# A change to a kernel

A Trainium2 kernel in Tile. Each change is traced through the code before it is run; then its result is given, and at the end why.

## The inputs

From the reference program:

~~~python
D_MODEL = 2048
BATCH = 1
SEQ = 512
DEPTH = 1
N_MIXERS = 4
PLE_DIM = 256
EPS = 1e-6
BLOCK = 128
SWA_HEADS = 32
SWA_KV_HEADS = 4
SWA_HEAD_DIM = 64
SWA_GROUP = SWA_HEADS // SWA_KV_HEADS
SWA_WIDTH = SWA_HEADS * SWA_HEAD_DIM
SWA_KV_WIDTH = SWA_KV_HEADS * SWA_HEAD_DIM
WINDOW = 128
REL_BUCKETS = 32
REL_MAX_DIST = 128
CONV_WIDTH = D_MODEL
CONV_TAPS = 3
SSM_WIDTH = D_MODEL
SSM_GROUP = 16
SSM_STATE = 64
SSM_GROUPS = SSM_WIDTH // SSM_GROUP
DT_MIN = 1e-3
DT_MAX = 1e-1
FOX_HEADS = 32
FOX_HEAD_DIM = 64
FOX_WIDTH = FOX_HEADS * FOX_HEAD_DIM
kernel_name = 'hybrid_swa_conv_s5_fox_trunk'
~~~

The reference program's inputs, by name, type and shape:

~~~text
x: float32 [1, 512, 2048]
p: float32 [1, 1, 512, 256]
norm_g: float32 [1, 2048]
final_g: float32 [2048]
rel_bias: float32 [32, 32]
swa_w_in: float32 [1, 2048, 4608]
swa_w_out: float32 [1, 2048, 2048]
swa_sinks: float32 [1, 32]
conv_w_in: float32 [0, 2048, 8192]
conv_kernel: float32 [0, 3, 2048]
conv_w_out: float32 [0, 2048, 2048]
ssm_w_in: float32 [0, 2048, 4096]
ssm_lam_re: float32 [0, 128, 64]
ssm_lam_im: float32 [0, 128, 64]
ssm_log_dt: float32 [0, 128]
ssm_b_re: float32 [0, 128, 64, 16]
ssm_b_im: float32 [0, 128, 64, 16]
ssm_c_re: float32 [0, 128, 16, 64]
ssm_c_im: float32 [0, 128, 16, 64]
ssm_d: float32 [0, 2048]
ssm_w_glu: float32 [0, 2048, 4096]
ssm_b_glu: float32 [0, 4096]
ssm_w_out: float32 [0, 2048, 2048]
fox_w_in: float32 [0, 2048, 8192]
fox_w_fg: float32 [0, 2048, 32]
fox_b_fg: float32 [0, 32]
fox_w_out: float32 [0, 2048, 2048]
ple_proj: float32 [1, 256, 2048]
ple_norm: float32 [1, 2048]
ple_gate: float32 [1, 2048, 2048]
~~~

## The kernel

This version passes the check below. Parts that the changes do not touch are left out, as marked.

~~~python
from contextlib import ExitStack
from functools import partial as partial_of
import numpy as np
import concourse.bass as bass
import concourse.tile as tile
from concourse import mybir
from concourse.masks import make_identity
from concourse._compat import with_exitstack
F32 = mybir.dt.float32
F32R = mybir.dt.float32r
AF = mybir.ActivationFunctionType
ALU = mybir.AluOpType
AX = mybir.AxisListType
PSUM = bass.MemoryType.PSUM
D = 2048
S = 512
P = 128
KC = D // P
NB = S // P
# ... lines 20 to 24 left out
HB = P // 2
QB = P // GROUP
# ... lines 27 to 31 left out
PLE = 256
# ... lines 33 to 46 left out
def trunk_kernel(ctx: ExitStack, tc: tile.TileContext, a: dict):
# ... lines 48 to 54 left out
    others = {"s": banks_s.enter_context(tc.tile_pool(name="psum_s", bufs=2, space=PSUM))}
# ... lines 56 to 59 left out
    acts = pool("acts", bufs=KC // 2)
    mid = ExitStack()
    more = mid.enter_context(tc.tile_pool(name="more", bufs=KC // 2))
    def quarter(name):
        return whole.tile([P, 4, S], F32, tag="quarter", name=name)
    def bank(name, tag):
        return others.get(tag, psum).tile([P, 512], F32, tag=tag, name=name)
    WE = 1024
    class Weights:
        def __init__(self):
            self.srcs, self.raw, self.made, self.open = [], [], [], []
        def add(self, src):
            self.srcs.append(src)
        def load(self, upto):
            for i in range(len(self.raw), upto):
                self.raw.append(wpool.tile([P, WE], F32, tag="wraw", name=f"wraw{i}"))
# ... lines 76 to 83 left out
        def low(self):
            lo, raw, hi = self.open.pop(0)
# ... lines 86 to 90 left out
    def mm3(ps, sh, sl, mh, ml, first, last, more=False):
        nc.tensor.matmul(ps, sh, mh, start=first, stop=False, skip_group_check=more)
        nc.tensor.matmul(ps, sh, ml, start=False, stop=False, skip_group_check=more)
        nc.tensor.matmul(ps, sl, mh, start=False, stop=last, skip_group_check=more)
# ... lines 95 to 108 left out
    for _ in range(WARM):
# ... lines 110 to 116 left out
    def run(gen):
        for _ in gen:
            pass
    def rsqrt_mean(out, ssq, n, nm):
        w = out.shape[-1]
        ms = const.tile([P, w], F32, name=f"ms_{nm}")
        rt = const.tile([P, w], F32, name=f"rt_{nm}")
        y = const.tile([P, w], F32, name=f"y_{nm}")
        t = const.tile([P, w], F32, name=f"t_{nm}")
        nc.vector.tensor_scalar(ms, ssq, 1.0 / n, EPS, op0=ALU.mult, op1=ALU.add)
        nc.scalar.activation(rt, ms, AF.Sqrt)
        yield
        nc.vector.reciprocal(y, rt)
        nc.vector.tensor_mul(t, y, y)
        nc.vector.tensor_mul(t, t, ms)
        nc.vector.tensor_scalar(t, t, -0.5, 1.5, op0=ALU.mult, op1=ALU.add)
        nc.vector.tensor_mul(out, y, t)
    kinds, upto = [], {"q": 2, "g": 0}
    for kind in "qq" + "qqqqggg" * (KVH - 1) + "ggggggg":
        kinds.append((kind, upto[kind]))
        upto[kind] += 1
    for kind, c in kinds:
        for n in range(2):
            W.add(a["w_gate_in" if kind == "g" else "w_q"][c][:, n * WE : (n + 1) * WE])
    for k in range(KC):
# ... lines 142 to 150 left out
        room = acts if k < KC // 2 else more
# ... lines 152 to 209 left out
    def make_q(n, e, lo):
# ... lines 211 to 215 left out
        src = raw_q[kv, b // 2][:, :, b % 2 * P : b % 2 * P + P].rearrange("p u (g q) -> p g u q", q=QB)
        at = q.rearrange("p g (u e) q -> p g u e q", e=2)
# ... lines 218 to 275 left out
    U, T, PT, O, gates, biases = {}, {}, {}, {}, {}, {}
# ... lines 277 to 289 left out
        src = diffs["all"][:, (n - 1) * S : n * S]
# ... lines 291 to 343 left out
    def biased(i):
# ... lines 345 to 348 left out
        seen, pr = views(i)
        if g < 2:
            out = pr[:, :, :n]
            for u in range(2):
                at = (2 - g) * HB - (s + u) * QB
                nc.vector.tensor_add(out[:, u], s_ps[:, u, :n], bias[:, at : at + n])
            nc.vector.tensor_add(out, s_ps[:, :, n : 2 * n], out)
        else:
            fold = HB if odd or s else 2 * QB
            w = t.shape[-1]
            at = 1 + s * QB
# ... lines 360 to 367 left out
    SM = {}
    def exps(i):
        seen, sm = views(i)[0], SM[i]
# ... lines 371 to 379 left out
    def turn(i):
        pr = views(i)[1]
        T.pop(i)
        pt = PT[i] = bank(f"pt{i}", "t")[:, :256]
        for u in range(2):
            nc.tensor.transpose(pt[:, u * P : (u + 1) * P], pr[:, u, :], ident)
# ... lines 386 to 389 left out
    def low(i):
# ... lines 391 to 394 left out
        if g >= 2:
# ... lines 396 to 399 left out
            sign = -1 if g % 2 else 1
            for low in range(2):
                nc.gpsimd.affine_select(
                    out=cols(own[places[g % 2 ^ low]]), in_=cols(r[here, low].bitcast(F32)),
                    pattern=[[sign * QB, 2], [0, GROUP], [sign, QB]], compare_op=ALU.is_ge, fill=0.0,
                    base=sign * s * QB - g % 2, channel_multiplier=-sign,
                )
        PT[i] = (r, own)
    def weigh(i):
        kv, j, g, s = where(i)
        n, b = divmod(g, 2)
        r, own = PT.pop(i)
        if j == 0:
            U[kv] = apool.tile([P, 4, S], F32, tag="u", name=f"u{kv}", bufs=2)
        if j % 2 == 0:
            O[kv] = bank(f"o{i}", "o").rearrange("p (g u e q) -> p g u e q", u=4, e=2, q=QB)
# ... lines 416 to 418 left out
        for low in range(2):
            nc.tensor.matmul(out, first, r[:, low], start=low == 0, stop=own is None and low == 1)
        if own is not None:
# ... lines 422 to 426 left out
    def cross(i):
        kv, j, g, s = where(i)
        if s:
            tmp = TMP[i] = apool.tile([P, 4, 4, QB], F32, tag="tmp", name=f"tmp{i}", bufs=1)
            for e, (o, x) in enumerate(sides):
                nc.scalar.copy(tmp[o], O[kv][x, :, :, e, :])
    def merge(i):
        kv, j, g, s = where(i)
        if s:
            tmp, ops = TMP.pop(i), O[kv]
            dst = U[kv][:, :, g * HB : (g + 1) * HB].rearrange("p u (g q) -> p g u q", q=QB)
            for e, (o, x) in enumerate(sides):
                nc.vector.tensor_add(dst[o], ops[o, :, :, e, :], tmp[o])
        if j == STEPS - 1:
            for c in range(4 * kv, 4 * kv + 4):
                weighed.add(c)
                if c in open_gates:
                    due.append(c)
    weighed, open_gates, due = set(), set(), []
    ah, al = {}, {}
    def gate_value():
        c = due.pop(0)
        src = gates[c // 4][:, c % 4, :]
# ... lines 450 to 452 left out
    def evac_gate(c, ps):
        if c % 4 == 0:
            gates[c // 4] = quarter(f"gate{c // 4}")
        g = gates[c // 4][:, c % 4, :]
        nc.vector.tensor_mul(g, ps, rb)
        nc.scalar.activation(ps, g, AF.Tanh, scale=0.5)
        def rest():
            nc.vector.scalar_tensor_tensor(out=g, in0=ps, scalar=1.0, in1=g, op0=ALU.add, op1=ALU.mult)
            open_gates.add(c)
            if c in weighed:
                due.append(c)
        fill.append((None, rest))
    fill = []
# ... lines 466 to 479 stand in the diff
        t = tc.dram_tile([P, WE], F32, name=nm)
        copies.append((t, first))
        adds.append((t, more))
        return t
    def small_sum(of, q, first, more):
        for i in range(2):
            small[of, q, i] = sum_of(first(i), more(i), f"small_{of}_{q}_{i}")
    def large_sum(nm, p, only=range(2)):
        for jj in only:
            for m in range(4):
                first = {7: (1, 2), 5: (1, 1)}.get(p)
                summed[nm, p, jj, m] = sum_of(
                    block(nm, *first, jj, m) if first else summed[nm, 7 if p == 6 else 6, jj, m],
# ... lines 493 to 498 stand in the diff
    small_sum(2, 6, lambda i: small[2, 7, i], lambda i: small_piece(0, 0, i))
    large_sum("w_out", 6)
    small_sum(2, 4, lambda i: small[2, 6, i], lambda i: small_piece(1, 0, i))
# ... lines 502 to 524 stand in the diff
            self.specs, self.base, self.made, self.grown, self.due = [], {}, {}, {}, []
            self.first4, self.last4 = 0, 0
        def add(self, kind, srcs, key=None):
            self.specs.append((kind, srcs, key))
        def _prepare(self, i):
            kind, src, key = self.specs[i]
            if kind == "grow":
                t = self.grown[key]
                nc.gpsimd.dma_start(t, src, accum_op=ALU.add)
            else:
                if kind == "seed":
                    t = self.grown[key] = rooms[0].tile([P, WE], F32, tag="grown", name=f"grown{i}", bufs=8)
                elif FIRST_RING <= i < LAST_RING:
# ... lines 538 to 540 left out
                nc.sync.dma_start(t.rearrange("p (k c) -> p k c", k=2) if kind == "proj" else t, src)
            self.base[i] = t
        def _split(self, i):
            raw = self.base.pop(i)
# ... lines 545 to 549 left out
            nc.scalar.copy(hi, raw)
            nc.vector.tensor_sub(lo, raw, hi.bitcast(F32))
            self.made[i] = tuple([t[:, :512], t[:, 512:]] for t in (hi, lo))
        def split_last(self, k, hi, lo):
            i = len(self.specs) - 8 + k
            raw = self.base.pop(i)
            nc.scalar.copy(hi, raw)
            nc.vector.tensor_sub(lo, raw, hi.bitcast(F32))
            self.made[i] = tuple([t[:, :512], t[:, 512:]] for t in (hi, lo))
        done = 0
        def ahead(self, i):
            last = len(self.specs) - 9
            for n in range(max(i, 0), min(i + REACH, last) + 1):
                kind = self.specs[n][0]
                if n in self.base or n < self.done or kind == "grow":
                    continue
                if FIRST_RING <= n < LAST_RING:
# ... lines 567 to 573 stand in the diff
                self.done += 1
        def get(self, i):
            self.ahead(i)
            kind, _, key = self.specs[i]
# ... lines 578 to 591 stand in the diff
            self.nm, self.made = nm, {}
        def forms(self):
            v = lambda r, c: gates[2 + c][:, :, 256 + r * P : 256 + (r + 1) * P]
            v11, v12, v21, v22 = v(0, 0), v(0, 1), v(1, 0), v(1, 1)
            for q in ORDER_IN:
                src, sub = {
                    1: (v11, None), 7: (v11, (v21, v11)), 6: (v11, (v22, v11)), 2: (v12, None),
                    5: (v21, (v21, v22)), 4: (v22, None), 3: (v12, (v12, v11)),
# ... lines 600 to 602 left out
                fh = acts.tile([P, 4, P], F32R, tag="ah", name=f"ih{q}")
                fl = acts.tile([P, 4, P], F32R, tag="al", name=f"il{q}")
                if q == 1:
                    nc.scalar.mul(fh, src, -1.0)
                    nc.vector.scalar_tensor_tensor(
                        out=fl, in0=src, scalar=-1.0, in1=fh.bitcast(F32), op0=ALU.mult, op1=ALU.subtract
                    )
                else:
                    nc.scalar.copy(fh, src)
# ... lines 612 to 621 stand in the diff
                5: (t5, (v21, v22)), 4: (v22, None), 3: (t, (v12, t)),
# ... lines 623 to 629 stand in the diff
                    out=fl, in0=src, scalar=-1.0, in1=fh.bitcast(F32), op0=ALU.mult, op1=ALU.subtract
                )
            else:
                nc.scalar.copy(fh, src)
                nc.vector.tensor_sub(fl, src, fh.bitcast(F32))
            ahead[q] = fh, fl
            yield
    inside = Inside("w_out")
    SHARED = [(3, 0, 0), (3, 0, 1), "n", (3, 0, 2), "n", "n", (3, 0, 3), "n", (3, 1, 0), "n", "n", (3, 1, 1), "n", "n", (3, 1, 2), (3, 1, 3)]
    SHARED += ["n"] * (14 - SHARED.count("n"))
    OUT = [(p, jj, m) for p in (1, 7) for jj in range(2) for m in range(4)]
    for n in (15, 14):
        OUT.insert(n, "m")
    for p, between in ((6, "01111011"), (5, "11101110")):
        for n in range(8):
            OUT.append((p, n // 4, n % 4))
# ... lines 646 to 652 stand in the diff
            smalls = [(q, i) for q in ORDER_IN for i in range(2)]
            for step in OUT:
                if step == "m":
                    q, i = smalls.pop(0)
                    raw = {1: (0, 0), 2: (1, 0), 3: (1, 1)}.get(q)
                    B.add("one", small_piece(*raw, i) if raw else small[2, q, i])
                    continue
                if step == "n":
                    q, i = parts.pop(0)
                    raw = {1: (0, 0), 2: (1, 0), 3: (1, 1)}.get(q)
                    B.add("one", large_piece(*raw, i) if raw else small[4, q, i])
                    continue
                p, jj, m = step
                if (nm, p) in SUMS:
                    src = summed[nm, p, jj, m]
                else:
                    src = block(nm, *{1: (1, 1), 2: (2, 1), 3: (2, 2), 6: (1, 1)}[p], jj, m)
# ... lines 670 to 698 stand in the diff
        def steps(self, p):
            self.made[p] = []
            for h in range(2):
                a11, a21 = self.q[h][:, :, :256], self.q[h][:, :, 256:]
                a12, a22 = self.q[2 + h][:, :, :256], self.q[2 + h][:, :, 256:]
                if self.nm == "o":
                    src, sub = {
                        1: (a11, None), 7: (a11, (a21, a11)), 2: (a12, None), 6: (a11, (a22, a11)),
                        5: (a21, (a21, a22)), 3: (a12, (a12, a11)), 4: (a22, None),
# ... lines 708 to 714 stand in the diff
                    nc.vector.tensor_sub(src, *sub)
                    yield
                for n in range(2):
                    v = src[:, 2 * n : 2 * n + 2]
                    fh = acts.tile([P, 2, 256], F32R, tag="ah", name=f"fh{self.nm}{p}_{h}{n}")
                    fl = acts.tile([P, 2, 256], F32R, tag="al", name=f"fl{self.nm}{p}_{h}{n}")
                    if p == 1:
                        nc.scalar.mul(fh, v, -1.0)
                        nc.vector.scalar_tensor_tensor(
                            out=fl, in0=v, scalar=-1.0, in1=fh.bitcast(F32), op0=ALU.mult, op1=ALU.subtract
                        )
                    else:
                        nc.scalar.copy(fh, v)
                        nc.vector.tensor_sub(fl, v, fh.bitcast(F32))
                    self.made[p].append((fh, fl))
                    yield
    out_forms = Forms(gates, "o")
    first_form = out_forms.steps(1)
    def projections():
        for m, (kind, c) in enumerate(kinds):
            ps = bank(f"{kind}ps{c}", "p")
            for k in range(KC):
                if m == len(kinds) - 1 and k % 8 == 0:
                    B.ahead(k // 8 - 2)
                if m == len(kinds) - 1 and k in (2, 5, 12, 14):
                    next(first_form, None)
                wh, wl = W.made[2 * m + k // 8]
                mm3(ps, wh[:, k % 8, :], wl[:, k % 8, :], xh[k], xl[k], k == 0, k == KC - 1)
                if k == KC - 1:
                    if kind == "q":
# ... lines 745 to 747 left out
                yield
    proj = projections()
# ... lines 750 to 757 left out
    at = 0
    def ksteps(n):
        nonlocal at
        for _ in range(n):
            while len(W.made) <= min(at // 8, len(W.srcs) - 1):
                W.split()
            at += 1
            next(proj)
    def splits(ahead):
        return len(W.made) <= min(at // 8 + ahead, len(W.srcs) - 1)
    for n in range(2 * 2):
        while splits(2):
            W.split()
        ksteps(8)
        for v in range(SUM_START // 4):
            sum_weights(n * (SUM_START // 4) + v)
# ... lines 774 to 782 left out
    for i in range(blocks + 3):
# ... lines 784 to 792 left out
        while W.open:
            W.low()
        if 2 <= i < blocks + 2:
            turn(i - 2)
# ... lines 797 to 825 left out
        todo = left // (blocks + 2 - i) if i < blocks + 2 else 0
        left -= todo
        ksteps(todo)
        if i < blocks:
            for n in range(i * SUM_REST // blocks, (i + 1) * SUM_REST // blocks):
                sum_weights(SUM_START + n)
    while W.open:
        W.low()
    for _ in proj:
        pass
    while fill:
        fill.pop(0)[1]()
    while due:
# ... lines 839 to 842 left out
    late = pool("late", reuse_waits="tile")
    rooms.append(late)
    spare = late.tile([P, 2 * WE], F32R, name="spare")
    rooms.append(spare)
    B.first4, B.last4 = FOURTH
    x1 = [late.tile([P, NB, 512], F32, name=f"x1_{j}") for j in range(4)]
    fg = late.tile([P, D], F32, name="fg")
    pTh = late.tile([P, 2, S], F32R, name="pTh")
    pTl = late.tile([P, 2, S], F32R, name="pTl")
    ssq2 = const.tile([P, NB, 4], F32, name="ssq2")
    ssq3 = const.tile([P, NB, 5], F32, name="ssq3")
    chain = {}
# ... lines 855 to 883 stand in the diff
        nc.gpsimd.dma_start(
            x1[j][:, 2:], a["x"].rearrange("(t p) d -> p t d", p=P)[:, 2:, j * 512 : (j + 1) * 512], accum_op=ALU.add
        )
    def partial(nm):
        return late.tile([P, 2, 2, 512], F32, tag="partial", name=nm, bufs=2)
    def squares(t, j):
        junk = late.tile([P, 512], F32, tag="junk", name=f"junk{j}_{t}", bufs=3)
        nc.scalar.activation(junk, x1[j][:, t, :], AF.Square, accum_out=ssq2[:, t, j : j + 1])
    hT = {}
    VECTOR_TURNS = {(6, 0), (7, 0)}
    def turn(kp, th, tag):
        g = kp // 2
        if g not in hT:
            hT[g] = quarter(f"hT{g}")
        tp = bank(f"tp{kp}_{th}", tag)
        for n in range(2):
            k = 2 * kp + n
            for tb in range(2):
                src = x1[k // 4][:, 2 * th + tb, (k % 4) * P : (k % 4 + 1) * P]
                nc.tensor.transpose(tp[:, (2 * n + tb) * P : (2 * n + tb + 1) * P], src, ident)
        for n in range(2):
            k = 2 * kp + n
            out, src = hT[g][:, k % 4, th * 256 : th * 256 + 256], tp[:, n * 256 : n * 256 + 256]
            if (kp, th) in VECTOR_TURNS:
                nc.vector.tensor_scalar_mul(out, src, pn[:, k : k + 1])
# ... lines 909 to 915 stand in the diff
            1: [(c11, -1)], 2: [(c11, 1)], 7: [(c22, 1), (c21, -1)], 6: [(c21, -1)], 5: [(c22, 1)], 3: [(c12, 1)],
            4: [(c21, 1)],
        }[p]
        for (j, t), sign in whither:
            xt = x1[j][:, t, :]
            if p == 7:
                nc.scalar.mul(xt, ps, float(sign))
            elif sign > 0:
# ... lines 924 to 928 left out
    def part(p, jj):
        ps = banks(p, jj, "o")
        f = out_forms.made[p]
        first = p not in (6, 5, 3)
        for m in range(4):
            fh, fl = f[m]
            bh, bl = B.get(at)
            for kk in range(2):
                k = 2 * m + kk
                for tb in range(2):
                    mm3(ps[tb], fh[:, kk, blk(tb)], fl[:, kk, blk(tb)], bh[kk], bl[kk], first and k == 0, k == 7, not first)
            if m == 3:
                posts = [partial_of(add_y, p, jj, tb, ps[tb]) for tb in range(2)]
                if p == 1:
                    held[p, jj] = posts
# ... lines 944 to 954 stand in the diff
            for i in range(2):
                bh, bl = B.get(at)
                fh, fl = forms[q]
                for kk in range(2):
# ... lines 959 to 972 stand in the diff
                nc.vector.tensor_add(xt, ps, xt)
            else:
                nc.vector.tensor_sub(xt, xt, ps)
            if q in (2, 5, 3, 4):
                squares(t, j)
    def turns_of(*v):
        for kp, th, tag in v:
            turn(kp, th, tag)
# ... lines 981 to 987 stand in the diff
        (5, 1, 1): [inner_forms], (5, 1, 2): [inner_forms], (5, 1, 3): [inner_forms], (3, 0, 0): [inner_forms],
        (3, 0, 1): [partial_of(turn, 0, 0, "o")],
        (3, 0, 3): [inner_forms, partial_of(turn, 1, 0, "o")], 4: [inner_forms], 6: [inner_forms],
        (3, 1, 0): [partial_of(turn, 2, 0, "o")],
        (3, 1, 1): [partial_of(turn, 3, 0, "o")],
        7: [partial_of(turn, 4, 0, "s")], 8: [partial_of(turn, 5, 0, "s"), ple_first],
        9: [partial_of(turn, 4, 1, "o"), ple_first], 10: [partial_of(turn, 6, 0, "p"), partial_of(turn, 7, 0, "p")],
# ... lines 995 to 1000 stand in the diff
    order = ExitStack()
    order.enter_context(
        tc.manual_schedule(
# ... lines 1004 to 1011 stand in the diff
            order.close()
        if step == "n":
            next(inner)
            step, p = seen, None
            seen += 1
        elif step == "m":
            next(inner2)
            step, p = ("m", seen2), None
            seen2 += 1
            if seen2 % 2 == 0:
                next(smalls, None)
        else:
            p, jj, m = step
            if m == 0:
                made[p, jj] = part(p, jj)
                later.extend(held.pop(waiting.get((p, jj)), ()))
            next(made[p, jj], None)
        for _ in range(len(later) if step in (8, 9) else -(-len(later) // 2)):
            later.pop(0)()
        later.extend(coming)
        coming.clear()
        if step in x_at:
            load_x(x_at[step])
        if p in ahead and (p != 5 or seen2 >= 10):
            next(ahead[p], None)
            if (jj, m) == (1, 3):
# ... lines 1038 to 1045 stand in the diff
    pT = wpool.tile([P, WE], F32, tag="wraw", name="pT").rearrange("p (k t) -> p k t", k=2)
    nc.sync.dma_start(pT, a["pT"])
    nc.scalar.copy(pTh, pT)
# ... lines 1049 to 1055 stand in the diff
    def gated(t, j, zin, z, e_ps, c=slice(0, 512)):
        n = done[t]
        done[t] += 1
        xt = x1[j][:, t, c]
        nc.scalar.activation(z, zin, AF.Sigmoid, scale=rstd2[:, t : t + 1])
        yield
        nc.vector.tensor_mul(z, e_ps[:, c], z)
        nc.vector.tensor_add(xt, xt, z)
        yield
# ... lines 1065 to 1070 left out
    def gain(j):
        return fg[:, j * 512 : (j + 1) * 512]
# ... lines 1073 to 1075 left out
        queue.dma_start(a["out"][t * P : (t + 1) * P, j * 512 : (j + 1) * 512], x1[j][:, t, :])
    def row(t, j, yn):
        xt = x1[j][:, t, :]
        nc.vector.scalar_tensor_tensor(out=xt, in0=xt, scalar=yn, in1=gain(j), op0=ALU.mult, op1=ALU.mult)
    def written():
        ctx.enter_context(
            tc.manual_schedule(
                engines={getattr(mybir.EngineType, v) for v in ("PE", "SP", "DVE", "Activation", "Pool")}
# ... lines 1084 to 1101 stand in the diff
                nc.vector.tensor_add(v7, ps[tb], v7)
                zs.append((2 + tb, 2 + jj, v7, v7))
            else:
                zs.append((tb, 2 + jj, ps[tb], late.tile([P, 512], F32, tag="junk", name=f"z{jj}_{tb}", bufs=3)))
        return [gated(*z, e[z[0]]) for z in zs]
    def gate_later(*v):
        zs = gate(*v)
        if zs:
# ... lines 1110 to 1116 stand in the diff
            return
        if k % 2:
# ... lines 1119 to 1155 stand in the diff
        for n, v in enumerate(less or ()):
            nc.tensor.matmul(ps[:, c], minus, v, start=n == 0, stop=False)
        for k in range(8):
            fh, fl = f[k // 2]
            bh, bl = B.made[at_ple[4, jj] + k // 2]
            mm3(ps[:, c], fh[:, k % 2, blk(tb)], fl[:, k % 2, blk(tb)], bh[k % 2][:, c], bl[k % 2][:, c], k == 0 and not less, k == 7)
        e_ps = embed(2 + tb, w[jj], e_tag, c)
        z = s2[:, jj, tb, c]
        def opened():
            if less:
                return gated(2 + tb, jj, ps[:, c], z, e_ps, c)
            nc.vector.tensor_sub(z, ps[:, c], z)
            return gated(2 + tb, jj, z, z, e_ps, c)
        return opened
    two = gate(3, 1, ps, e)
    for g in two:
        next(g)
    minus = late.tile([P, P], F32R, name="minus")
    less = [late.tile([P, 256], F32R, name=f"less{n}") for n in range(2)]
    nc.scalar.mul(minus, ident, -1.0)
    nc.scalar.copy(less[0], s2[:, 1, 1, 256:])
    nc.vector.tensor_sub(less[1], s2[:, 1, 1, 256:], less[0].bitcast(F32))
    for g in two:
        next(g)
    split_last(7)
    for g in two:
        run(g)
    yn2 = const.tile([P, 3], F32, name="yn2")
    ssum = const.tile([P, 3], F32, name="ssum")
    nc.vector.tensor_reduce(ssum[:, :2], ssq3[:, :2, :4], axis=AX.X, op=ALU.add)
    root = rsqrt_mean(yn2[:, :2], ssum[:, :2], D, "r3")
    next(root)
    g = block(0, 0, "s", "o")()
    run(root)
    next(g)
# ... lines 1191 to 1193 left out
    next(g)
    run(g)
# ... lines 1196 to 1198 left out
    g = block(1, 0, "s", "t")()
    next(g)
    for j in (2, 3):
        by_gain(2, j)
    next(g)
    run(g)
    for j in (2, 3):
        by_gain(3, j)
    nc.vector.tensor_reduce(ssum[:, 2:], ssq3[:, 2, :4], axis=AX.X, op=ALU.add)
    root = rsqrt_mean(yn2[:, 2:], ssum[:, 2:], D, "r4")
    next(root)
    g = block(0, 1, "p", "o")()
    run(root)
    next(g)
# ... lines 1213 to 1215 left out
    for j in (2, 3):
        nc.scalar.mul(x1[j][:, 2, :], x1[j][:, 2, :], yn2[:, 2:])
# ... lines 1218 to 1220 left out
    base, ms, rt, im, ys, nw, yn = (const.tile([P, 1], F32, name=f"{v}_3") for v in ("base", "ms", "rt", "im", "ys", "nw", "yn"))
# ... lines 1222 to 1299 left out
~~~

## The check

Each version is built for the chip and then run in the instruction-level simulator with its race detector on. The run must end, and the outputs must be finite and agree with the reference within bounds. A version can fail by a data race, a semaphore race, a deadlock, NaN or inf, wrong values, a read of memory that it has not written, or a refusal by the build. The simulator fills memory that was never written with NaN and refuses most reads of bytes that still belong to an earlier tile. Tile gives a tile its slot at its first write; tiles of one tag take their slots in the order in which the code first writes them, while other ready work may be reordered; a deadlock over slots is found when the kernel is built. The race detector takes semaphore waits and drains, with what follows from them, as order. Queue order serves between TensorE's matmuls and transposes, except in the row-tile case below; on another engine it does not order a compute instruction's write after an earlier compute instruction's read, whatever the distance. It also counts as data races, when nothing orders them, two engines on one PSUM bank and 32-partition quadrant, reads included; two matmuls from different row tiles of one tiling mode into one bank and quadrant; and two Pool instructions in which different Q7 cores both read or both write the same 16 partitions, the cores being counted from each operand's start partition. A wait on an engine's compute instruction covers its earlier compute instructions. Most reads of SBUF or PSUM bytes last written under another tensor's name are refused, padding included.

## Change 1, to the kernel above

~~~diff
--- before.py
+++ after.py
@@ -466,14 +466,16 @@
     def blk(t):
         return slice(t * P, (t + 1) * P)
     rooms = []
-    ORDER_OUT, ORDER_PLE = (1, 7, 2, 6, 5, 3, 4), (2, 7, 1, 6, 5, 3, 4)
+    ORDER_PLE = (1, 7, 6, 5, 3, 4)
     summed, copies, adds = {}, [], []
     def block(nm, r, c, jj, m):
         return a[nm][2 * (c - 1) + jj, 4 * (r - 1) + m]
     SUMS = [("w_out", 7), ("w_out", 5), ("w_out", 6), ("ple_gate", 7), ("ple_gate", 5)]
     small = {}
-    def small_piece(kh, jj, i):
-        return block("w_out", 2, 1, jj, 2 * kh + i)
+    def small_piece(kh, jj, i, nm="w_out"):
+        return block(nm, 2, 1, jj, 2 * kh + i)
+    def gate_piece(*v):
+        return small_piece(*v, "ple_gate")
     def large_piece(kh, jj, i):
         return summed["w_out", 4, jj, 2 * kh + i]
     def sum_of(first, more, nm):
@@ -493,6 +495,7 @@
                     block(nm, *{7: (2, 2), 5: (1, 2), 6: (1, 1), 4: (2, 1)}[p], jj, m),
                     f"{nm}_{p}_{jj}_{m}",
                 )
+    large_sum("ple_gate", 5, (0,))
     small_sum(2, 7, lambda i: small_piece(0, 1, i), lambda i: small_piece(1, 1, i))
     small_sum(2, 5, lambda i: small_piece(0, 0, i), lambda i: small_piece(0, 1, i))
     large_sum("w_out", 7)
@@ -502,23 +505,37 @@
     large_sum("w_out", 5)
     large_sum("w_out", 4)
     large_sum("ple_gate", 7, (0,))
+    small_sum("g", 7, lambda i: gate_piece(0, 1, i), lambda i: gate_piece(1, 1, i))
+    small_sum("g", 5, lambda i: gate_piece(0, 0, i), lambda i: gate_piece(0, 1, i))
     small_sum(4, 7, lambda i: large_piece(1, 1, i), lambda i: large_piece(0, 1, i))
     for i in range(2):
         small[4, 5, i] = large_piece(0, 1, i)
         copies.append(None)
         adds.append((small[4, 5, i], large_piece(0, 0, i)))
+    small_sum("g", 6, lambda i: small["g", 7, i], lambda i: gate_piece(0, 0, i))
     large_sum("ple_gate", 7, (1,))
     small_sum(4, 6, lambda i: small[4, 7, i], lambda i: large_piece(0, 0, i))
-    large_sum("ple_gate", 5, (0,))
+    small_sum("g", 4, lambda i: small["g", 6, i], lambda i: gate_piece(1, 0, i))
+    for n in range(2):
+        copies.append(None)
+        adds.append(None)
     small_sum(4, 4, lambda i: small[4, 6, i], lambda i: large_piece(1, 0, i))
+    LATE_SUMS = len(copies)
     large_sum("ple_gate", 5, (1,))
-    SUM_START = 8
+    late_sums = [(c, v) for c, v in zip(copies[LATE_SUMS:], adds[LATE_SUMS:])]
+    del copies[LATE_SUMS:], adds[LATE_SUMS:]
+    SUM_START = 16
     SUM_REST = 2 * len(copies) + 6 - SUM_START
+    LATE_AT = ((1, 0, 0), (1, 0, 2)), (8, 10), (9, 11), (10, 12)
+    def late_copy(n):
+        nc.sync.dma_start(*late_sums[n][0])
+    def late_add(n):
+        nc.gpsimd.dma_start(*late_sums[n][1], accum_op=ALU.add, max_dma_last_dim=8192)
     def sum_weights(i):
         if i % 2 == 0 and i // 2 < len(copies):
             if copies[i // 2]:
                 nc.sync.dma_start(*copies[i // 2])
-        elif i % 2 == 1 and 0 <= i // 2 - 3 < len(adds):
+        elif i % 2 == 1 and 0 <= i // 2 - 3 < len(adds) and adds[i // 2 - 3]:
             nc.gpsimd.dma_start(*adds[i // 2 - 3], accum_op=ALU.add, max_dma_last_dim=8192)
     class Pieces:
         def __init__(self):
@@ -567,7 +584,9 @@
                     sooner = len(rooms) > 0
                 else:
                     sooner = kind == "seed" and n <= i + 6
-                if sooner or n <= i + 3:
+                    if n >= LAST_RING and kind != "seed":
+                        sooner = n <= i + AHEAD and sum(self.specs[v][0] in ("one", "proj") for v in self.base) < 3
+                if sooner or (n <= i + 3 and n < LAST_RING):
                     self._prepare(n)
             while self.done <= min(i + (3 if self.first4 <= i < self.last4 - 2 else 2), last):
                 self._split(self.done)
@@ -578,14 +597,13 @@
             if kind in ("seed", "grow"):
                 n = next((n for n in range(i + 1, len(self.specs)) if self.specs[n][2] == key), None)
                 if n is not None:
-                    self.due.append((i + 6, partial_of(self._prepare, n)))
+                    self.due.append((i + (6 if self.specs[i][0] == "seed" else GROW), partial_of(self._prepare, n)))
             while self.due and self.due[0][0] <= i:
                 self.due.pop(0)[1]()
             return self.made.pop(i)
     B = Pieces()
-    FIRST_RING, LAST_RING, REACH = 4, 68, 9
+    FIRST_RING, LAST_RING, REACH, AHEAD, GROW = 4, 68, 9, 7, 12
     FOURTH = 6, 68
-    FINAL_G = 6
     ORDER_IN = (1, 7, 6, 2, 5, 4, 3)
     class Inside:
         def __init__(self, nm):
@@ -612,10 +630,10 @@
                     nc.vector.tensor_sub(fl, src, fh.bitcast(F32))
                 self.made[q] = fh, fl
                 yield
-    def small_forms(ahead):
-        v = lambda r, c: gates[2 + c][:, :, r * P : (r + 1) * P]
+    def small_forms(ahead, of, temps, room):
+        v = lambda r, c: of[2 + c][:, :, r * P : (r + 1) * P]
         v11, v12, v21, v22 = v(0, 0), v(0, 1), v(1, 0), v(1, 1)
-        t, t5 = (fg[:, n * 512 : (n + 1) * 512].rearrange("p (k t) -> p k t", k=4) for n in range(2))
+        t, t5 = (temps[:, n * 512 : (n + 1) * 512].rearrange("p (k t) -> p k t", k=4) for n in range(2))
         for n, q in enumerate(ORDER_IN):
             src, sub = {
                 1: (v11, None), 7: (t, (v21, v11)), 6: (t, (v22, t)), 2: (v12, None),
@@ -623,7 +641,7 @@
             }[q]
             if sub:
                 nc.vector.tensor_sub(src, *sub)
-            fh, fl = (w[:, n % 2].rearrange("p (k t) -> p k t", k=4) for w in (pTh, pTl))
+            fh, fl = room(n)
             if q == 1:
                 nc.scalar.mul(fh, src, -1.0)
                 nc.vector.scalar_tensor_tensor(
@@ -646,7 +664,17 @@
             if between[n] == "1":
                 OUT.append("m")
     OUT += SHARED
-    def add_stage(nm, order):
+    PLE = [(1, n // 4, n % 4) for n in range(8)]
+    for n in range(8):
+        PLE.append((7, n // 4, n % 4))
+        if n in (5, 6):
+            PLE.append("m")
+    for n in range(8):
+        PLE += [(6, n // 4, n % 4), "m"]
+    PLE += [(5, 0, 0), "m", (5, 0, 1), "m", (5, 0, 2), ("e", 1, 0), (5, 0, 3), "m", (5, 1, 0), "m"]
+    PLE += [(5, 1, 1), ("e", 1, 1), (5, 1, 2), ("e", 5, 0), (5, 1, 3), ("e", 5, 1)]
+    PLE += [(3, 0, m) for m in range(4)] + [("e", 3, 0)] + [(3, 1, m) for m in range(4)] + [("e", 3, 1)]
+    def add_stage(nm):
         at = {}
         if nm == inside.nm:
             parts = [(q, i) for q in ORDER_IN for i in range(2)]
@@ -670,29 +698,32 @@
                 B.add("one", src)
             return
         def add_embeds(p, jj):
-            if nm == "ple_gate" and p in (1, 5, 3, 4):
-                j = jj + 2 * (p in (5, 3))
-                B.add("proj", a["ple_proj"].rearrange("(k p) d -> p k d", p=P)[:, :, j * 512 : (j + 1) * 512])
-        for p in order:
-            for jj in range(2):
-                if nm == "ple_gate" and (p, jj) == (4, 0):
-                    for v in range(2):
-                        at["e", v] = len(B.specs)
-                        add_embeds(p, v)
+            j = jj + 2 * (p in (5, 3))
+            B.add("proj", a["ple_proj"].rearrange("(k p) d -> p k d", p=P)[:, :, j * 512 : (j + 1) * 512])
+        smalls = [(q, i) for q in ORDER_IN for i in range(2)]
+        for step in PLE + [("e", 4, 0), ("e", 4, 1)] + [(4, n // 4, n % 4) for n in range(8)]:
+            if step == "m":
+                q, i = smalls.pop(0)
+                raw = {1: (0, 0), 2: (1, 0), 3: (1, 1)}.get(q)
+                B.add("one", gate_piece(*raw, i) if raw else small["g", q, i])
+                continue
+            if step[0] == "e":
+                at[step] = len(B.specs)
+                add_embeds(*step[1:])
+                continue
+            p, jj, m = step
+            if m == 0:
                 at[p, jj] = len(B.specs)
-                for m in range(4):
-                    if (nm, p) in SUMS:
-                        src = summed[nm, p, jj, m]
-                    else:
-                        src = block(nm, *{1: (1, 1), 2: (2, 1), 3: (2, 2), 6: (1, 1), 4: (2, 1)}[p], jj, m)
-                    growing = 7, 6, 4
-                    kind = "seed" if p == growing[0] else "grow" if p in growing else "one"
-                    B.add(kind, src, (nm, jj, m) if p in growing else None)
-                if p != 4:
-                    add_embeds(p, jj)
+            if (nm, p) in SUMS:
+                src = summed[nm, p, jj, m]
+            else:
+                src = block(nm, *{1: (1, 1), 3: (2, 2), 6: (1, 1), 4: (2, 1)}[p], jj, m)
+            growing = 7, 6, 4
+            kind = "seed" if p == growing[0] else "grow" if p in growing else "one"
+            B.add(kind, src, (nm, jj, m) if p in growing else None)
         return at
-    add_stage(inside.nm, ORDER_OUT)
-    at_ple = add_stage("ple_gate", ORDER_PLE)
+    add_stage(inside.nm)
+    at_ple = add_stage("ple_gate")
     class Forms:
         def __init__(self, quarters, nm):
             self.q, self.nm, self.made = quarters, nm, {}
@@ -708,7 +739,7 @@
                     }[p]
                 else:
                     src, sub = {
-                        2: (a12, None), 7: (a21, (a21, a11)), 1: (a11, None), 6: (a21, (a22, a21)),
+                        7: (a21, (a21, a11)), 1: (a11, None), 6: (a21, (a22, a21)),
                         5: (a11, (a11, a21)), 3: (a12, (a12, a21)), 4: (a22, None),
                     }[p]
                 if sub:
@@ -855,29 +886,23 @@
     def banks(p, jj, nm):
         if p in (6, 5, 3):
             return chain[jj]
-        tag = ("to" if p == 7 or (nm, p) == ("o", 2) else "sp")[jj]
+        tag = ("to" if p == 7 else "sp")[jj]
         ps = [bank(f"{nm}{p}_{jj}_{tb}", tag) for tb in range(2)]
         if p == 1:
             chain[jj] = ps
         return ps
     later = []
-    def some_later(parts):
-        for _ in range(-(-len(later) // parts)):
-            later.pop(0)()
-    def unit(p, jj, at, forms, todo):
-        ps = banks(p, jj, forms.nm)
-        f = forms.made[p]
+    def unit(p, jj, ps):
+        f = ple_forms.made[p]
         first = p not in (6, 5, 3)
         for m in range(4):
-            bh, bl = B.get(at[p, jj] + m)
+            bh, bl = B.get(at)
             for kk in range(2):
                 k = 2 * m + kk
                 fh, fl = f[m]
                 for tb in range(2):
                     mm3(ps[tb], fh[:, kk, blk(tb)], fl[:, kk, blk(tb)], bh[kk], bl[kk], first and k == 0, k == 7, not first)
-            some_later(4 - m)
-            todo()
-        return ps
+            yield
     def load_x(j):
         nc.sync.dma_start(x1[j][:, :2], a["x"].rearrange("(t p) d -> p t d", p=P)[:, :2, j * 512 : (j + 1) * 512])
     def add_x(j):
@@ -909,7 +934,7 @@
             else:
                 nc.scalar.mul(out, src, pn[:, k : k + 1])
     ple_forms = Forms(hT, "g")
-    ple_first = ple_forms.steps(2)
+    ple_first = ple_forms.steps(1)
     def add_y(p, jj, tb, ps):
         c11, c12, c21, c22 = ((2 * v + jj, 2 * u + tb) for u in range(2) for v in range(2))
         whither = {
@@ -944,11 +969,11 @@
                 else:
                     coming.extend(posts)
             yield
-    def inner_part(p, forms, tags):
+    def inner_part(p, forms, tags, put):
         x = None
         for q in ORDER_IN:
             if q in (1, 7, 2, 4):
-                ps = bank(f"o{p}_{q}", tags[q])
+                ps = bank(f"i{p}_{q}", tags[q])
                 x = ps if q == 1 else x
             else:
                 ps = x
@@ -959,14 +984,14 @@
                     k = 2 * i + kk
                     mm3(ps, fh[:, k], fl[:, k], bh[kk], bl[kk], q in (1, 7, 2, 4) and k == 0, k == 3, q in (6, 5, 3))
                 if i == 1:
-                    coming.append(partial_of(add_in, p, q, ps))
+                    coming.append(partial_of(put, p, q, ps))
                 yield
+    WHITHER = {
+        1: [((0, 0), -1)], 2: [((0, 0), 1)], 7: [((1, 1), 1), ((1, 0), -1)], 6: [((1, 0), -1)],
+        5: [((1, 1), 1)], 3: [((0, 1), 1)], 4: [((1, 0), 1)],
+    }
     def add_in(p, q, ps):
-        whither = {
-            1: [((0, 0), -1)], 2: [((0, 0), 1)], 7: [((1, 1), 1), ((1, 0), -1)], 6: [((1, 0), -1)],
-            5: [((1, 1), 1)], 3: [((0, 1), 1)], 4: [((1, 0), 1)],
-        }[q]
-        for (r, c), sign in whither:
+        for (r, c), sign in WHITHER[q]:
             j, t = c, (2 if p == 4 else 0) + r
             xt = x1[j][:, t, :]
             if sign > 0:
@@ -981,7 +1006,9 @@
     x_at = {(1, 1, 2): 0, (7, 0, 2): 1, (6, 1, 1): 2, (6, 1, 3): 3}
     waiting = {(7, 0): (1, 0), (6, 0): (1, 1)}
     small_made = {}
-    smalls = small_forms(small_made)
+    smalls = small_forms(
+        small_made, gates, fg, lambda n: (w[:, n % 2].rearrange("p (k t) -> p k t", k=4) for w in (pTh, pTl))
+    )
     held, coming = {}, []
     inner_forms = inside.forms()
     extra = {
@@ -995,6 +1022,9 @@
         11: [partial_of(turn, 5, 1, "o"), ple_first],
         12: [partial_of(turn, 6, 1, "o"), ple_first], 13: [partial_of(turn, 7, 1, "o")],
     }
+    for n, (copy, add) in enumerate(LATE_AT):
+        extra.setdefault(copy, []).append(partial_of(late_copy, n))
+        extra.setdefault(add, []).append(partial_of(late_add, n))
     extra[7, 0, 2] = extra[7, 1, 0] = [smalls]
     extra[6, 0, 0] = [partial_of(add_x, 0), partial_of(add_x, 1)]
     extra[6, 0, 1] = [partial_of(add_x, 2), partial_of(add_x, 3)]
@@ -1004,8 +1034,8 @@
             engines={getattr(mybir.EngineType, v) for v in ("PE", "SP", "Pool", "DVE", "Activation")}
         )
     )
-    made, inner, seen = {}, inner_part(4, inside.made, {1: "t", 4: "t", 7: "o", 2: "o"}), 0
-    inner2, seen2 = inner_part(2, small_made, {1: "t", 7: "t", 2: "o", 4: "o"}), 0
+    made, inner, seen = {}, inner_part(4, inside.made, {1: "t", 4: "t", 7: "o", 2: "o"}, add_in), 0
+    inner2, seen2 = inner_part(2, small_made, {1: "t", 7: "t", 2: "o", 4: "o"}, add_in), 0
     ahead = {p: out_forms.steps(n) for p, n in zip((1, 7, 6, 5), (7, 6, 5, 3))}
     for at, step in enumerate(OUT):
         if at == 20:
@@ -1038,8 +1068,6 @@
                 run(ahead[p])
         for f in extra.get(step, ()):
             next(f, None) if hasattr(f, "send") else f()
-        if step == FINAL_G:
-            nc.sync.dma_start(fg, a["final_g"].partition_broadcast(P))
     run(ple_first)
     rstd2 = const.tile([P, NB], F32, name="rstd2")
     ss2 = const.tile([P, NB], F32, name="ss2")
@@ -1049,7 +1077,7 @@
     nc.vector.tensor_sub(pTl, pT, pTh.bitcast(F32))
     done = {t: 0 for t in range(NB)}
     def embed(t, w, tag, c=slice(0, 512)):
-        e_ps = bank(f"e{t}_{done[t]}", tag)
+        e_ps = bank(f"e{t}_{at}_{c.start}", tag)
         for k in range(2):
             mm3(e_ps[:, c], pTh[:, k, blk(t)], pTl[:, k, blk(t)], w[0][k][:, c], w[1][k][:, c], k == 0, k == 1)
         return e_ps
@@ -1084,18 +1112,26 @@
             )
         )
     s2, s7 = partial("s2"), partial("s7")
+    c11 = fg.rearrange("p (j t c) -> p j t c", j=2, t=2)
+    temps = late.tile([P, 2 * 512], F32, name="temps")
+    def put_in(p, q, ps):
+        for (r, c), sign in WHITHER[q]:
+            v = c11[:, c, r]
+            if sign > 0:
+                nc.vector.tensor_add(v, ps, v)
+            else:
+                nc.vector.tensor_sub(v, v, ps)
     turns = [(kp, 1) for kp in range(4)]
     def gate(p, jj, ps, e):
         zs = []
         for tb in range(2):
             v2, v7 = s2[:, jj, tb], s7[:, jj, tb]
-            if p == 2:
-                nc.scalar.copy(v2, ps[tb])
-            elif p == 7:
+            if p == 7:
                 nc.scalar.copy(v7, ps[tb])
+            elif p == 1 and not e:
+                nc.scalar.mul(c11[:, jj, tb], ps[tb], -1.0)
             elif p == 1:
-                nc.vector.tensor_sub(v2, v2, ps[tb])
-                zs.append((tb, jj, v2, v2))
+                zs.append((tb, jj, c11[:, jj, tb], c11[:, jj, tb]))
             elif p == 6:
                 nc.vector.tensor_add(v2, ps[tb], v7)
             elif p == 5:
@@ -1110,7 +1146,7 @@
             z, y = zs
             later[:0] = [lambda: (next(z), next(y)), lambda: next(z), lambda: next(y), lambda: (run(z), run(y))]
     rooms4 = {}
-    early = {(6, 1, 2): 0, (5, 0, 2): 1, (5, 0, 3): 2, (5, 1, 2): 3, (5, 1, 3): 4, (3, 0, 3): 5, (3, 1, 2): 6}
+    early = {(5, 1, 1): 0, (5, 1, 2): 1, (5, 1, 3): 2, (3, 0, 0): 3, (3, 0, 2): 4, (3, 1, 0): 5, (3, 1, 2): 6}
     def split_last(k):
         if k == 0:
             B.split_last(k, spare[:, :WE], spare[:, WE:])
@@ -1119,37 +1155,66 @@
             rooms4[(k - 1) // 2] = quarter(f"last{k}").rearrange("p k t -> p (k t)").bitcast(F32R)
         lo = late.tile([P, WE], F32R, tag="grown", name=f"low{k}", bufs=8)
         B.split_last(k, rooms4[(k - 1) // 2][:, (k - 1) % 2 * WE : ((k - 1) % 2 + 1) * WE], lo)
-    for n, p in enumerate(ORDER_PLE[:-1]):
-        nxt = ple_forms.steps(ORDER_PLE[n + 1])
-        if n == 1:
+    FINAL_G = 3, 1, 0
+    gate_made = {}
+    gate_smalls = small_forms(
+        gate_made, hT, temps,
+        lambda n: (acts.tile([P, 4, P], F32R, tag=f"a{v}", name=f"g{v}{n}") for v in "hl"),
+    )
+    inner = inner_part("g", gate_made, {1: "t", 7: "t", 2: "o", 4: "o"}, put_in)
+    E_TAGS = {(1, 0): "o", (1, 1): "t", (5, 0): "o", (5, 1): "t", (3, 0): "o", (3, 1): "t"}
+    psums, made, seen = {}, {}, 0
+    for at, step in enumerate(PLE, len(OUT)):
+        if step == (7, 0, 0):
             written()
-        for jj in range(2):
-            calls = iter(range(4))
-            def todo():
-                k = early.get((p, jj, next(calls)))
-                if turns:
-                    turn(*turns.pop(0), "t")
-                    if not turns:
-                        nc.vector.tensor_reduce(ss2, ssq2, axis=AX.X, op=ALU.add)
-                        run(rsqrt_mean(rstd2, ss2, D, "r2"))
-                    return
+        if step == "m":
+            next(inner)
+            seen += 1
+            if seen % 2 == 0:
+                next(gate_smalls, None)
+        elif step[0] == "e":
+            while later:
+                later.pop(0)()
+            p, jj = step[1:]
+            w = B.get(at)
+            e = {t: embed(t, w, E_TAGS[p, jj]) for t in ((2, 3) if p == 5 else (0, 1))}
+            if (p, jj) != (3, 1):
+                later.insert(0, partial_of(gate_later, p, jj, psums[p, jj], e))
+        else:
+            p, jj, m = step
+            if m == 0:
+                psums[p, jj] = banks(p, jj, "g")
+                made[p, jj] = unit(p, jj, psums[p, jj])
+                if jj == 0:
+                    nxt = ple_forms.steps(ORDER_PLE[ORDER_PLE.index(p) + 1])
+            next(made[p, jj])
+            for _ in range(-(-len(later) // 2)):
+                later.pop(0)()
+            if turns:
+                turn(*turns.pop(0), "t")
+                if not turns:
+                    nc.vector.tensor_reduce(ss2, ssq2, axis=AX.X, op=ALU.add)
+                    run(rsqrt_mean(rstd2, ss2, D, "r2"))
+            else:
                 next(nxt, None)
-                if p == 2:
+                if p == 1:
                     next(nxt, None)
-                if k is not None:
-                    split_last(k)
-            ps = unit(p, jj, at_ple, ple_forms, todo)
-            e = {}
-            if p in (1, 5, 3):
-                w = B.get(at_ple[p, jj] + 4)
-                for t in (0, 1) if p in (1, 3) else (2, 3):
-                    e[t] = embed(t, w, "to"[jj])
-            if (p, jj) != (3, 1):
-                later.insert(0, partial_of(gate_later, p, jj, ps, e))
-        run(nxt)
+                if step in early:
+                    split_last(early[step])
+            if m == 3 and p in (1, 7, 6):
+                later.insert(0, partial_of(gate_later, p, jj, psums[p, jj], {}))
+            if (jj, m) == (1, 3):
+                run(nxt)
+            if step in ((7, 0, 2), (7, 1, 0)):
+                next(gate_smalls)
+            if step == FINAL_G:
+                nc.sync.dma_start(fg, a["final_g"].partition_broadcast(P))
+        later.extend(coming)
+        coming.clear()
     while later:
         later.pop(0)()
-    w = [B.get(at_ple["e", jj]) for jj in range(2)]
+    ps = psums[3, 1]
+    w = [B.get(at_ple["e", 4, jj]) for jj in range(2)]
     f = ple_forms.made[4]
     def block(jj, tb, tag, e_tag, c=slice(0, 512), less=None):
         ps = bank(f"last{jj}_{tb}_{c.start}", tag)
~~~

### Trace

1. The diff, hunk by hunk.
- `ORDER_PLE` loses product 2; `ORDER_OUT` goes; `gate_piece` reads `block("ple_gate", 2, 1, jj, ..)`.
- DRAM sums: `ple_gate` 5 (0,) moves to the front, eight `small["g", q, i]` sums are added, two `None` pairs, the last eight sums become `late_sums`, `SUM_START` 8 to 16.
- `Pieces.ahead`: new rule for `n >= LAST_RING`; `GROW = 12` delays the second grow.
- `small_forms` takes `of`, `temps`, `room`.
- New list `PLE`; `add_stage` follows it.
- `banks` drops the ("o", 2) case; `unit` becomes a generator; `ple_first` is form 1.
- `inner_part` takes `put`; `WHITHER` is hoisted.
- `LATE_AT` hooks go into `extra`; the `final_g` load leaves the OUT loop.
- `c11` aliases `fg`; new `temps` [P, 1024] F32 in `late`; `put_in`; `gate` branches.
- New PLE loop, new `early`, `FINAL_G = 3, 1, 0`, `E_TAGS` on "o" and "t".

2. Are all late sums issued? `large_sum("ple_gate", 5, (1,))` runs `for m in range(4)` for one jj, so `late_sums` holds 4 entries, not eight as step 1 said. `LATE_AT` has 4 pairs. Steps (1,0,0), (1,0,2), 8 to 12 all occur in OUT, and each copy precedes its add. The overwriting lines `extra[7, 0, 2] = ...` and `extra[6, 0, 0] = ...` hit none of these keys. The reader (5,1,0) comes in PLE, far later.

3. Distance of copy and add in `sum_weights`. Copy c issues at i=2c, add c at i=2c+7. A copy of entry c' sees add c when c' ≥ c+4. Entries: ple5 0-3, small(2,7) 4-5, small(2,5) 6-7, w7 8-15, small(2,6) 16-17, w6 18-25, small(2,4) 26-27, w5 28-35, w4 36-43, ple7 44-47, g7 48-49, g5 50-51, (4,7) 52-53, (4,5) 54-55, g6 56-57, ple7 58-61, (4,6) 62-63, g4 64-65, None 66-67, (4,4) 68-69. g6 copies g7: distance 8. g4 copies g6: 8. (4,4) copies (4,6): 6. (4,7) copies `large_piece(1,1,i)` at c'=52,53 and its adds read `large_piece(0,1,i)` at 52,53, before add 54,55 alters it in place. (4,6) adds `large_piece(0,0,i)`, unaltered. Last add: i=2·69+7=145, and SUM_START+SUM_REST=146 covers it. The start loop makes 4×4=16 calls.

4. Piece indices. OUT: 16+2, then 8+6, 8+6, then SHARED 8+14: 68 steps, equal to `LAST_RING`. PLE: 8, 10, 16, 14, 10 = 58 steps, at 68 to 125, one spec each, so `B.get(at)` matches. "m" count 2+8+4=14. ("e",4,0/1) are 126,127; product 4 is 128-135; `last` = 127.

5. Prefetch rule. Product 7 seeds are 76-81, 83, 85. Product 6 grows are 86, 88, …, 100, due at seed+6: 82 for 86, 89 for 98, 91 for 100. Split of n happens in `ahead(n-2)`: 86 splits at 84, prepared at 82; closed. For "one" and "proj" specs past 68, preparation needs fewer than 3 held. At get(66) three (68,69,70) can be held and 68 splits; get(67) prepares nothing new, splits 69; get(68) prepares 71,72, splits 70. Held pieces are the lowest unsplit ones, so the piece to split is present. The tag lines 538-540 are left out.

6. Second grows are due at i+12: key (0,0) 98, then 100, 102, 104, 106, 108, 110, 112. `early` splits: k=0 at (5,1,1)=110, k=1 at 112, k=2 at 114, k=3 at (3,0,0)=116, later ones after 112. Each `base` entry exists in time. The lows of tag "grown" (bufs 8) start at k=1, after raw 0 was split into `spare`.

7. Inner forms. `next(gate_smalls)` at (7,0,2) and (7,1,0) makes forms 1 and 7 before the first "m" at 82. Each even `seen` makes one more, two ahead. They read columns :256 of `hT[2]`, `hT[3]`, which is a12. a12 is overwritten only by form 3, `(a12, (a12, a21))`, first stepped at (5,0,0)=102. Inner form 3 is the seventh, made at seen=10, step 101. The reads come first in code order. Those columns were turned at OUT steps 7, 8, 10.

8. Arithmetic of c11. Old: P2 − P1 into v2. New: `nc.scalar.mul(c11[:, jj, tb], ps[tb], -1.0)`, then `put_in` adds the inner product a12·b21, with r on tb and c on jj, as `add_in` does with j=c, t=r. The gate of (1,0) runs at step 72, of (1,1) at 76, each before (6,·) resumes the chain and before the first `put_in` after 84. Unlike outer product 7, `put_in` accumulates for q=7, right because c11 is seeded. v2 is now first written by `tensor_add(v2, ps[tb], v7)` at p=6, with v7 copied at steps 80 and 86 or 88.

9. Is c11 complete when gated? c11[jj=0]: tb0 takes q=1,2; tb1 takes 7,6,4. q=4 ends at "m" 12, step 105, its put pops at (5,0,2)=106; ("e",1,0)=107 flushes `later`. c11[jj=1] takes 3 (tb0), 7, 5; q=3 ends at 110's predecessor "m" 14 (step 110 by count: 102,m103,104,m105,106,e107,108,m109,110,m111). So (5,1,0)=110 and (5,1,1)=112, correcting step 6 by two: k=0 at 112, k=1 at 114, all still after the dues. The put of q=3 pops at 112, before ("e",1,1)=113. `if q == 1` chains x on "t", used through q=3.

10. PSUM slots. Tag "t": turns at 68-71, (7,0) two banks, freed by the copies at step 80; inner q1 and q7 then take them. q7 frees at 86. Tag "o": (7,1) banks freed at 86 and after; q2 at "m" 7 (step 95), q4 at step 103. ("e",1,0) wants two "o" banks: q2 and q4 are both put by 106. ("e",1,1) wants two "t": x is put at 112. Each later "e" flushes the previous gate first. The `psum` bufs line is left out; two per tag is what `banks` uses.

11. Chain reads against resumed matmuls: gate (6,0) inserted at 92 runs at 94, (5,0,0) is 102; gate (6,1) inserted at 100 runs at 102, before 110. Gate (5,0) is inserted at ("e",5,0)=115 and pops at 116, before (3,0,0)=118. Gate (5,1) is inserted at 117 and pops at 118, before (3,1,0)=123.

12. `fg` reuse. The last c11 read, `tensor_add(xt, xt, z)` of gate (1,1), is flushed at 115; the load of `final_g` is at 123; `by_gain` comes after the loop. `fg` as temps in OUT ends before 72. Same tile name throughout.

13. Space. `temps` adds 4096 bytes a partition; the total cannot be formed. Tags "ah"/"al" now hold two inner forms beside 4 current and up to 4 next outer forms; lines 152-153 and the split tags are left out. At p=6: 4 current tiles, freed only through (6,1,m), plus next tiles one per step and 2 inner, against bufs 8. At (6,0,3): 4+4+2=10 wanted; form 5 steps begin with a sub, so steps 86-92 give sub, tile, tile, sub: 4+2+2=8. The inner form written at 93 reuses a slot freed by inner q6 matmuls; tiles at 94, 96 follow the freed f[0], f[1].

14. Weighing. No certain fault is found. The tightest points are the slot count of step 13 and SBUF space. The riskiest new access is the `final_g` load over `c11`, closed by `while later: later.pop(0)()` at ("e",5,0). The forecast is a pass.

Verdict before the run: it passes the check (chance of passing: 66 in 100).

### Result

The version passed the check.

## Why change 1 passed

A near version produced NaN or inf:

~~~text
NonfiniteError: ple_gate_5_1_0_812 has 131072 nan elements, 100%
~~~

From that version to this one:

~~~diff
--- before.py
+++ after.py
@@ -527,4 +527,5 @@
     SUM_START = 16
     SUM_REST = 2 * len(copies) + 6 - SUM_START
+    LATE_AT = ((1, 0, 0), (1, 0, 2)), (8, 10), (9, 11), (10, 12)
     def late_copy(n):
         nc.sync.dma_start(*late_sums[n][0])
@@ -1022,4 +1023,7 @@
         12: [partial_of(turn, 6, 1, "o"), ple_first], 13: [partial_of(turn, 7, 1, "o")],
     }
+    for n, (copy, add) in enumerate(LATE_AT):
+        extra.setdefault(copy, []).append(partial_of(late_copy, n))
+        extra.setdefault(add, []).append(partial_of(late_add, n))
     extra[7, 0, 2] = extra[7, 1, 0] = [smalls]
     extra[6, 0, 0] = [partial_of(add_x, 0), partial_of(add_x, 1)]
~~~

The change takes the four sums of `large_sum("ple_gate", 5, (1,))` out of the `sum_weights` stream with `del copies[LATE_SUMS:], adds[LATE_SUMS:]`. From then on only `late_copy` and `late_add` write those DRAM tiles, and only the loop `for n, (copy, add) in enumerate(LATE_AT):` calls them, through `extra`. `LATE_AT` has four pairs for four tiles. Every key is a step of `OUT`, each copy comes two steps before its add, and the assignments `extra[7, 0, 2] = ...` and `extra[6, 0, 0] = ...` overwrite none of these keys. The first reader is piece (5, 1, 0), index 110, loaded in `_prepare` at most `AHEAD` = 7 pieces early, well after `OUT` ends at 67.

The near version lacks `LATE_AT` and that loop, so both functions are defined and never called. The message names `ple_gate_5_1_0_812`, the m = 0 tile, with 131072 NaN elements: 128 × 1024, the whole `[P, WE]` tile, which is how the simulator fills memory never written.

The deciding rule comes from the code: a tile removed from one issue list needs another writer before its first read. On a chip the load would likely bring stale HBM bytes (not run).

The trace in hindsight. Step 2 decided it. False steps:
- 1: "the last eight sums": four (corrected in 2).
- 4: "8, 10, 16, 14, 10 = 58": 16 for product 5, 60 steps, 68 to 127; embeds 128, 129; product 4 130-137; `last` 129.
- 5: "At get(66) ... 68 splits": it splits at get(65); get(68) prepares 72 alone.
- 6: "(5,1,1)=110", "(3,0,0)=116": 112, 118 (corrected in 9).
- 9, 10: "pops at 112", "put at 112": two gate steps stand ahead; it runs in the flush at 113.
- 9: "q=3 ends at 110's predecessor": "m" 14 is step 111, after 110.
- 10: "q7 frees at 86": its matmuls are 87 and 89, its put 90.

Steps 5, 10 and 13 rested on left-out lines. The build settles slots and SBUF space.

To carry over. When a change cuts entries out of a list that a loop issues and stores them for later, find the call that now issues each entry, count calls against entries, and place them before the first read of those tiles.
